# A change to a kernel

A Trainium2 kernel in Tile. Each change is traced through the code before it is run; then its result is given, and at the end why.

## The inputs

From the reference program:

~~~python
D_MODEL = 1024
BATCH = 1
SEQ = 1024
DEPTH = 2
N_MIXERS = 2
N_LRU = (DEPTH + 1) // 2
N_FOX = DEPTH // 2
D_RNN = D_MODEL
LRU_BLOCKS = 16
LRU_BLOCK_DIM = D_RNN // LRU_BLOCKS
CONV_WIDTH = 4
LRU_C = 8.0
N_HEADS = 16
HEAD_DIM = D_MODEL // N_HEADS
Q_BLOCK = 128
D_FF = 4 * D_MODEL
EPS = 1e-6
NEG_INF = -1e30
kernel_name = "hawk_fox_interleaved_trunk"
_drawn_inputs = setup_inputs
def setup_inputs(seed: int = 0) -> dict:
    key = jax.random.key(seed)
    ks = jax.random.split(key, 20)
    f32 = jnp.float32
    nrm = lambda k, shape, fan_in: jax.random.normal(k, shape, f32) * (fan_in ** -0.5)
    a0 = jax.random.uniform(ks[12], (N_LRU, D_RNN), f32, minval=0.9, maxval=0.999)
    return {
        "x": jax.random.normal(ks[0], (BATCH, SEQ, D_MODEL), f32),
        "mix_norm": 1.0 + 0.02 * jax.random.normal(ks[1], (DEPTH, D_MODEL), f32),
        "mlp_norm": 1.0 + 0.02 * jax.random.normal(ks[2], (DEPTH, D_MODEL), f32),
        "mlp_w1": nrm(ks[3], (DEPTH, D_MODEL, D_FF), D_MODEL),
        "mlp_w2": nrm(ks[4], (DEPTH, D_FF, D_MODEL), D_FF),
        "lru_w_in": nrm(ks[5], (N_LRU, D_MODEL, 2 * D_RNN), D_MODEL),
        "lru_conv_w": nrm(ks[6], (N_LRU, CONV_WIDTH, D_RNN), CONV_WIDTH),
        "lru_conv_b": 0.02 * jax.random.normal(ks[7], (N_LRU, D_RNN), f32),
        "lru_w_r": nrm(ks[8], (N_LRU, LRU_BLOCKS, LRU_BLOCK_DIM, LRU_BLOCK_DIM), LRU_BLOCK_DIM),
        "lru_b_r": 0.1 * jax.random.normal(ks[9], (N_LRU, LRU_BLOCKS, LRU_BLOCK_DIM), f32),
        "lru_w_i": nrm(ks[10], (N_LRU, LRU_BLOCKS, LRU_BLOCK_DIM, LRU_BLOCK_DIM), LRU_BLOCK_DIM),
        "lru_b_i": 0.1 * jax.random.normal(ks[11], (N_LRU, LRU_BLOCKS, LRU_BLOCK_DIM), f32),
        "lru_lambda": jnp.log(a0) - jnp.log1p(-a0),
        "lru_w_out": nrm(ks[13], (N_LRU, D_RNN, D_MODEL), D_RNN),
        "fox_w_in": nrm(ks[14], (N_FOX, D_MODEL, 3 * D_MODEL + N_HEADS), D_MODEL),
        "fox_b_f": jax.random.uniform(ks[15], (N_FOX, N_HEADS), f32, minval=1.0, maxval=6.0),
        "fox_q_gain": 1.0 + 0.02 * jax.random.normal(ks[16], (N_FOX, HEAD_DIM), f32),
        "fox_k_gain": 1.0 + 0.02 * jax.random.normal(ks[17], (N_FOX, HEAD_DIM), f32),
        "fox_w_out": nrm(ks[18], (N_FOX, D_MODEL, D_MODEL), D_MODEL),
    }
def setup_inputs(seed=0):
    import zlib
    import numpy as np
    out = dict(_drawn_inputs(seed))
    spreads = {}
    factors = {'mix_norm': 4.195,
     'lru_b_r': 5.683,
     'lru_b_i': 3.745,
     'fox_q_gain': 8.0,
     'fox_k_gain': 8.0,
     'mlp_norm': 3.873}
    for name, (base, spread) in spreads.items():
        noise = np.random.default_rng([zlib.crc32(name.encode()), seed]).standard_normal(out[name].shape)
        drawn = base * np.exp(spread * noise) if base else spread * noise
        out[name] = __import__('jax').numpy.asarray(drawn.astype(out[name].dtype))
    for name, factor in factors.items():
        out[name] = (out[name] * factor).astype(out[name].dtype)
    return out
~~~

## The kernel

This version passes the check below. Parts that the changes do not touch are left out, as marked.

~~~python
# ... lines 1 to 4 stand in the diff
from concourse.masks import make_identity
from concourse._compat import with_exitstack
F32 = mybir.dt.float32
F32R = mybir.dt.float32r
AF = mybir.ActivationFunctionType
ALU = mybir.AluOpType
PSUM = bass.MemoryType.PSUM
DRAM = bass.MemoryType.DRAM
P = 128
# ... lines 14 to 17 left out
def tile_trunk(
    ctx: ExitStack,
# ... lines 20 to 34 left out
    fox_w_in: bass.AP,
# ... lines 36 to 40 left out
):
    nc = tc.nc
    S = x.shape[1]
    D = x.shape[2]
    FF = mlp_w1.shape[2]
    NH = fox_b_f.shape[1]
    HD = D // NH
    HPT = P // HD
    KT = D // P
    TT = S // P
    H = S // 2
    HB = H // P
    NCH = FF // D
    HALVES = (slice(0, H), slice(H, S))
    const = ctx.enter_context(tc.tile_pool(name="const", bufs=1))
    dram = ctx.enter_context(tc.tile_pool(name="dram", bufs=1, space=DRAM))
    def scope(name, side=None):
        return tc.tile_pool(name=name, bufs=1, side=side, reuse_waits="tile")
    now = {}
    psum = ctx.enter_context(tc.tile_pool(name="psum", bufs=1, space=PSUM))
    BANKS = {"pj": (0, 1), "sc": (2, 3), "tp": (4, 5), "mn": (6,), "pv": (7,),
             "out": (0, 1, 2, 3, 6, 7, 4, 5)}
    taken = {}
    def bank(tag):
        if isinstance(tag, str):
# ... lines 66 to 75 stand in the diff
    ones_h = const.tile([P, P], F32R, name="ones_h")
    pcol = const.tile([P, 2 * P], F32, name="pcol")
    sp8 = const.tile([P, 2, KT], F32, name="sp8")
    eps = const.tile([P, 1], F32, name="eps")
    nc.gpsimd.memset(eps, EPS)
    rho = const.tile([P, S], F32, name="rho")
    unit = const.tile([P, 1], F32, name="unit")
    nc.gpsimd.memset(unit, 1.0)
# ... lines 84 to 109 stand in the diff
    def pair_tiles(pool, tag):
        return [
            (
                pool.tile([P, S], F32R, tag=f"{tag}h{k}", name=f"{tag}h{k}"),
                pool.tile([P, S], F32R, tag=f"{tag}l{k}", name=f"{tag}l{k}"),
            )
            for k in range(KT)
        ]
    def gain_split(dst, src, g, sl):
        xh, xl = dst
        nc.scalar.activation(xh[:, sl], src, AF.Identity, scale=g)
        nc.vector.scalar_tensor_tensor(
            xl[:, sl], src, g, xh[:, sl].bitcast(F32), ALU.mult, ALU.subtract
        )
    def sumsq_add(ssq, src, first, hf, tmp):
        acc = ssq[:, HALVES[hf]]
        if first:
            nc.scalar.activation(acc, src, AF.Square)
        else:
            sq = tmp("sq")
            nc.scalar.activation(sq, src, AF.Square)
            nc.gpsimd.tensor_tensor(acc, acc, sq, ALU.add)
    def rsqrt(dst, v, bias, tmp, table):
        t = tmp("rs")
        with tc.issue_after(table):
            nc.scalar.activation(t, v, AF.Ln, bias=bias)
            nc.scalar.activation(dst, t, AF.Exp, scale=-0.5)
        t = tmp("rs")
        nc.scalar.activation(t, dst, AF.Square)
        nc.vector.scalar_tensor_tensor(t, v, bias, t, ALU.add, ALU.mult)
        nc.vector.tensor_scalar(t, t, -0.5, 1.5, ALU.mult, ALU.add)
        nc.vector.tensor_tensor(dst, dst, t, ALU.mult)
    def ln_exp_table():
        return tc.keep_in_program_order(
            nc.scalar.preload_act_table_set("natural_log_exp_and_others")
        )
    def mean_bcast(sq, ones, tmp, tag="mn"):
# ... lines 147 to 159 stand in the diff
            tag = share.get(name, name)
            return pool.tile([P, H], dt, tag=tag, name=f"t_{name}", bufs=bufs.get(tag, 1))
        return tmp
# ... lines 163 to 170 stand in the diff
        tmp = temps(st, sq=2)
        xt = []
        def load_x(hf):
            for t in range(hf * HB, (hf + 1) * HB):
                xt.append(st.tile([P, D], F32, name=f"xt{t}"))
                nc.sync.dma_start(xt[t], x[0, t * P:(t + 1) * P, :])
        prows = []
        for i in range(2):
            prows.append(st.tile([P, P], F32, name=f"prow{i}"))
            nc.vector.memset(prows[i], 0.0)
        n_rows = [0, 0]
        def rows(i, name, *aps):
            cols[name] = i * P + n_rows[i]
            c0 = 0
            for ap in aps:
                n, w = ap.shape
                nc.scalar.dma_start(prows[i][n_rows[i]:n_rows[i] + n, c0:c0 + w], ap)
                c0 += w
            n_rows[i] += n
        def to_columns(i):
            ps = bank("mn")
# ... lines 192 to 199 left out
        first_w = [load_w(lru_w_in[0], 0, c0) for c0 in (D, 0)]
        load_x(1)
        rows(1, "mlp", mlp_norm.rearrange("l (k p) -> (l k) p", p=P))
# ... lines 203 to 210 left out
        nc.vector.memset(cst[:, 0, :], 1.0 / D)
        nc.vector.memset(cst[:, 1, :], 0.0)
        for j in range(HPT):
            hs_ = slice(j * HD, (j + 1) * HD)
            nc.vector.memset(cst[hs_, 1, hs_], 1.0 / HD)
        nc.vector.tensor_copy(ones_d, cst[:, 0, :])
        nc.vector.tensor_copy(ones_h, cst[:, 1, :])
        def lru_rates():
            lam = pcol[:, cols["lam"]:cols["lam"] + KT]
            s1 = st.tile([P, KT], F32, name="s1")
            s2 = st.tile([P, KT], F32, name="s2")
            s3 = st.tile([P, KT], F32, name="s3")
            s4 = st.tile([P, KT], F32, name="s4")
            nc.vector.scalar_tensor_tensor(s1, lam, -1.0, lam, ALU.mult, ALU.min)
            nc.scalar.activation(s1, s1, AF.Sigmoid)
            nc.vector.tensor_scalar(s2, s1, -1.0, 2.0, ALU.mult, ALU.add)
            nc.vector.reciprocal(s2, s2)
            nc.vector.tensor_tensor(s2, s2, s1, ALU.mult)
            nc.vector.tensor_tensor(s3, s2, s2, ALU.mult)
            n_terms = 10
            nc.vector.memset(s4, 2.0 / (2 * n_terms - 1))
            for j in range(n_terms - 2, -1, -1):
                nc.vector.tensor_tensor(s4, s4, s3, ALU.mult)
                nc.vector.tensor_scalar(s4, s4, 1.0, 2.0 / (2 * j + 1), ALU.mult, ALU.add)
            nc.vector.tensor_tensor(s4, s4, s2, ALU.mult)
            nc.vector.tensor_scalar(s1, lam, -1.0, 0.0, ALU.mult, ALU.max)
            nc.vector.tensor_tensor(s4, s4, s1, ALU.add)
            nc.vector.tensor_scalar(sp8[:, 0, :], s4, 8.0, None, ALU.mult)
            nc.vector.tensor_scalar(sp8[:, 1, :], s4, -8.0, None, ALU.mult)
        ssq = st.tile([P, S], F32, name="ssq")
        for hf in range(2):
            sl = HALVES[hf]
            xk = []
            for k in range(KT):
                ps = bank(("tp", "sc", "pv", "tp", "sc")[k % 5])
# ... lines 246 to 250 left out
                gain_split(acts[k], ps, col("mix", k), sl)
                xk.append(st.tile([P, H], F32, tag="xk", name="xk", bufs=2 * KT))
                nc.vector.tensor_copy(xk[k], ps)
                sumsq_add(ssq, xk[k], k == 0, hf, tmp)
                nc.sync.dma_start(x_sp[k][:, sl], xk[k])
            norm_rho(ssq, hf, tmp)
            if hf == 0:
                to_columns(1)
                lru_rates()
        for v, r0 in ((1.0, 0), (-1.0, 4)):
            rows_v = st.tile([NH, 2, S], F32, tag="pm", name="pm", bufs=2)
            nc.gpsimd.memset(rows_v, v)
# ... lines 263 to 283 stand in the diff
            nc.vector.tensor_tensor(t, a, b, ALU.subtract)
            return t
        yield "p1", x11
        yield "p2", x21
        t1 = made(x12, x11)
        yield "p5", t1
        t2 = made(x22, t1)
        yield "p6", t2
        yield "p7", made(x22, x12)
        yield "p3", x22
        yield "p4", made(x21, t2)
    def strassen(nd, load, right, evict, sp, n_s, behind=None):
# ... lines 296 to 310 stand in the diff
                return s2
            if p in ("p5", "p7"):
                return kept[u][0 if p == "p5" else 2]
            if p == "p3":
                a12 = raw(12, u)
                nc.vector.tensor_tensor(a12, a12, kept[u][1], ALU.subtract)
                return a12
            return raw({"p1": 11, "p2": 12, "p4": 22}[p], u)
        def new_banks(n):
            n_sets = 8 // nd
            s = (sets[0] + min(n, n_sets - 1)) % n_sets
            return [bank(s * nd + q) for q in range(nd)]
        banks = {}
        for p in PRODUCTS:
            if p in ("p1", "p2", "p5"):
                banks[p] = new_banks(("p1", "p2", "p5").index(p))
            else:
                banks[p] = banks["p5" if p == "p3" else "p1"]
            fresh = p in ("p1", "p2", "p5")
            for u in range(nu):
                src = left(p, u)
                w = weight_unit(src)
                for ii in range(ni):
                    i = u * ni + ii
                    x = right(p, i)
                    for q in range(nd):
                        c = (ii * nd + q) * P
                        wh, wl = w[:, 0, c:c + P], w[:, 1, c:c + P]
                        ps = banks[p][q]
                        go = dict(skip_group_check=not fresh)
                        nc.tensor.matmul(ps, wh, x[:, 0], start=fresh and i == 0, stop=False, **go)
                        nc.tensor.matmul(ps, wl, x[:, 0], start=False, stop=False, **go)
                        nc.tensor.matmul(ps, wh, x[:, 1], start=False, stop=i == NP - 1, **go)
# ... lines 344 to 347 left out
        sets[0] += min(3, 8 // nd - 1)
    def mixer_out(name, w2d, ys, g0, close):
        tu = ops_st.enter_context(scope(f"tu_{name}"))
        units = {
            p: [
                tu.tile([P, 2, H], F32R, name=f"u{p}{i}") if i < NP - 1 or p == "p1" else None
                for i in range(NP)
# ... lines 355 to 357 left out
        ssq = rho
        order = [i + a * NP for i in range(NP) for a in range(2)]
        ND = 3
        with scope(f"tp_{name}") as tp:
            tmp = temps(tp)
            xs, begun, last = {}, {}, None
            def prepare(i):
                for (a, hf), xd in xs.items():
                    nc.scalar.activation(
                        xd, xd, AF.Identity, scale=col("mlp", g0 + i + a * NP)
                    )
                new = lambda: tp.tile([P, H], F32, tag="t", name="t", bufs=3)
# ... lines 370 to 396 stand in the diff
                if n >= ND:
                    begin(d)
                a, i = divmod(d, NP)
                for hf in range(2):
# ... lines 401 to 407 stand in the diff
                    xs[a, hf] = xd
                if n % 2:
                    if i == NP - 1:
                        close()
                        last = ops_st.enter_context(scope(f"tv_{name}", "right"))
# ... lines 413 to 419 stand in the diff
            def norm():
                for hf in range(2):
                    norm_rho(rho, hf, lambda n, dt=F32: hp.tile(
                        [P, H], dt, tag="t", name=f"t_{n}", bufs=6), hf)
            for g in range(FF // (4 * P)):
                held, h = {}, {}
                def load(blk, u):
                    nh, kh = blk // 10 - 1, blk % 10 - 1
                    r, c = (kh * NP + 2 * u) * P, (4 * g + 2 * nh) * P
                    return w1[r:r + 2 * P, c:c + 2 * P].rearrange("(i p) n -> p i n", p=P)
                def store(p, q, t):
                    nc.sync.dma_start(hid[2 * g + q][PRODUCTS.index(p)], t)
                def hidden(key, q, c, hf):
                    t = hp.tile([P, H], F32, tag="h", name="h", bufs=8)
                    nc.vector.scalar_tensor_tensor(
                        t, c, 0.0, rho[:, HALVES[hf]], ALU.max, ALU.mult
# ... lines 436 to 438 left out
                def evict(p, q, ps):
                    if p in ("p1", "p6", "p5"):
                        held[p, q] = t = hp.tile([P, H], F32, tag="cp", name="cp", bufs=6)
                        nc.scalar.copy(t, ps)
# ... lines 443 to 445 left out
                    else:
                        t = held[{"p2": "p1", "p7": "p5", "p3": "p6"}[p], q]
                        nc.vector.tensor_tensor(t, ps, t, ALU.add)
                        hidden({"p2": 11, "p7": 22, "p3": 12}[p], q, t, p != "p2")
                    if p == "p4":
                        new = lambda: hp.tile([P, H], F32, tag="t", name="t", bufs=6)
                        for o, src in operand_sums(new, *(h[k, q] for k in (11, 12, 21, 22))):
                            store(o, q, src)
                strassen(2, load, lambda p, i: units[p][i], evict, sp, 2, None if g else norm)
        ops_st.close()
        between()
        with scope(f"t{layer}") as tp, scope(f"x{layer}") as xp, scope(f"q{layer}") as sp2:
            xs = [xp.tile([P, S], F32, name=f"x{d}") for d in range(KT)]
            sets[0] = 0
# ... lines 460 to 466 stand in the diff
                    j = NP * ch + u
                    r = (4 * (j // 2) + 2 * kh + j % 2) * P
                    return w2[r:r + P, nh * H:(nh + 1) * H].rearrange("(i p) n -> p i n", p=P)
# ... lines 470 to 476 stand in the diff
                    for n, hf, done in {
                        "p1": ((0, 0, False),), "p2": ((0, 0, True),), "p6": ((0, 1, False),),
                        "p5": ((1, 1, False),), "p7": ((1, 1, True),), "p3": ((0, 1, True),),
                        "p4": ((1, 0, True),),
                    }[p]:
                        d = q + n * NP
                        xd = xs[d][:, HALVES[hf]]
# ... lines 484 to 491 stand in the diff
        with scope("lru") as lp:
            def tmp(name, dt=F32):
                return lp.tile([P, S], dt, tag=name, name=f"l_{name}", bufs=1 + (name == "g"))
            graws = []
            for i in range(2):
                graws.append(lp.tile([P, 2, P], F32, name=f"graw{i}"))
                nc.gpsimd.memset(graws[i], 0.0)
            def gates(c, xc, xch, xcl, g, gh, gl):
                rg, ig = (tmp(bias) for bias in ("br", "bi"))
                for gi, (gt, bias) in enumerate(((rg, "br"), (ig, "bi"))):
                    for sl in HALVES:
                        ps = bank("tp")
# ... lines 504 to 510 left out
                a2 = tmp("a2")
                nc.scalar.activation(a2, rg, AF.Square)
                nc.vector.scalar_tensor_tensor(th, a2, 1.0, th, ALU.add, ALU.mult)
                nc.scalar.activation(th, th, AF.Sqrt)
                nc.gpsimd.tensor_tensor(ig, ig, xc, ALU.mult)
                nc.vector.tensor_tensor(ig, ig, th, ALU.mult)
                hs = tmp("hs")
                nc.vector.tensor_tensor_scan(hs, rg, ig, 0.0, ALU.mult, ALU.add)
                nc.vector.tensor_tensor(g, g, hs, ALU.mult)
                split_to(ys[c][0], ys[c][1], g)
            conv = None
            for c in range(KT):
                wx = load_w(lru_w_in[0], 0, D + c * P) if c else first_w[0]
                graw = graws[c % 2]
                for gi, gw in enumerate((lru_w_r, lru_w_i)):
                    for j in range(HPT):
                        js = slice(j * HD, (j + 1) * HD)
                        nc.sync.dma_start(graw[js, gi, js], gw[0, c * HPT + j])
                wg = load_w(lru_w_in[0], 0, c * P) if c else first_w[1]
                xp = lp.tile([P, 3 + S], F32, tag="xp", name="xp", bufs=1)
                nc.gpsimd.memset(xp[:, 0:3], 0.0)
                for hf in range(2):
                    ps = bank("pj")
                    project(ps, wx, acts, hf)
                    nc.vector.tensor_tensor(
                        xp[:, 3 + hf * H:3 + (hf + 1) * H], ps, rho[:, HALVES[hf]], ALU.mult
# ... lines 537 to 543 left out
                nc.vector.tensor_scalar(
                    xc, xp[:, 0:S], col("cw", c), col("cb", c), ALU.mult, ALU.add
                )
                for j in range(1, 4):
                    nc.vector.scalar_tensor_tensor(
                        xc, xp[:, j:j + S], col("cw", j * KT + c), xc, ALU.mult, ALU.add
# ... lines 550 to 552 left out
                g = tmp("g")
                for hf in range(2):
                    ps = bank("sc")
                    project(ps, wg, acts, hf)
                    nc.vector.tensor_tensor(g[:, HALVES[hf]], ps, rho[:, HALVES[hf]], ALU.mult)
                nc.scalar.activation(g, g, AF.Gelu_apprx_tanh)
# ... lines 559 to 566 stand in the diff
    def operands():
        now["a"] = a_st.enter_context(scope("a1", "right"))
        acts2.extend(pair_tiles(now["a"], "a"))
    def fin0(p, d, hf, xd, tmp):
        sl = HALVES[hf]
        gain_split(acts2[d], xd, col("mix", KT + d), sl)
# ... lines 573 to 583 stand in the diff
        mask = fp.tile([P, H], F32, name="mask")
        nc.gpsimd.memset(mask, 0.0)
        nc.gpsimd.affine_select(
            out=mask[:, H - P:], in_=mask[:, H - P:], compare_op=ALU.is_ge, fill=NEG,
            base=0, pattern=[[-1, P]], channel_multiplier=1,
        )
        gqk = fp.tile([P, 1], F32, name="gqk")
        nc.vector.tensor_copy(gqk, col("qkg"))
        nc.vector.tensor_scalar(gqk[:HD], gqk[:HD], HD ** -0.5, None, ALU.mult)
        table = ln_exp_table().ins
        def head_norm(ps, gain, hf):
            n = tmp("hn")
# ... lines 596 to 624 stand in the diff
                )
                nc.scalar.copy(k1[HD:, sl], n[HD:])
                nc.vector.tensor_tensor(
                    k1[:HD, sl], n[HD:], k1[HD:, sl].bitcast(F32), ALU.subtract
# ... lines 629 to 635 stand in the diff
            def half(hf):
                sl = HALVES[hf]
                ps = bank("pj")
                project(ps, w, acts2, hf)
                vn = tmp("sq")
                nc.vector.tensor_tensor(vn, ps, rho[:, sl], ALU.mult)
                pt = bank("mn")
                for b in range(HB):
                    nc.tensor.transpose(
                        pt[:, b * P:(b + 1) * P], vn[:, b * P:(b + 1) * P], ident
                    )
                src = pt.rearrange("p (b j d) -> p b j d", b=HB, j=HPT)
                for j in range(HPT):
                    vs = V[j][:, hf * HB:(hf + 1) * HB]
                    split_to(vs[:, :, 0, :], vs[:, :, 1, :], src[:, :, j, :])
            return V, half
        def softmax_rows(head, i):
            q1, q2, k1, k2 = head
            w = (i + 1) * P
            qs = slice(i * P, (i + 1) * P)
            E = fp.tile([P, S], F32, tag="E", name="E", bufs=4)
            mx = None
            cuts = [0, w] if w <= H else [0, min(H, w - 2 * P), w]
            for c0, c1 in zip(cuts, cuts[1:]):
                n = c1 - c0
                nn = max(n, 2 * P)
                ps = bank("sc")
                ks = slice(c0, c0 + nn)
                nc.tensor.matmul(ps[:, :nn], q1[:, qs], k1[:, ks], start=True, stop=False)
                nc.tensor.matmul(ps[:, :nn], q2[:, qs], k2[:, ks], start=False, stop=True)
                mc = fp.tile([P, 1], F32, tag="mx", name="mx", bufs=8)
                nc.vector.tensor_tensor_reduce(
                    E[:, c0:c1], ps[:, :n],
                    mask[:, H - n:] if c1 == w else zero.to_broadcast([P, n]),
                    -1.0, BIG if mx is None else mx, ALU.add, ALU.min, mc,
                )
                mx = mc
            den = fp.tile([P, 1], F32, tag="den", name="den", bufs=8)
            with tc.issue_after(table):
                nc.scalar.activation(
                    E[:, :w], E[:, :w], AF.Exp, bias=mx, scale=-1.0, accum_out=den
                )
            rden = fp.tile([P, 1], F32, tag="rden", name="rden", bufs=8)
            nc.vector.reciprocal(rden, den)
            nc.gpsimd.tensor_scalar(E[:, :w], E[:, :w], rden, 1.0, ALU.mult, ALU.mult)
            return E
        def transpose_rows(Es, b2, skip):
            pth = fp.tile([P, 2, 2, P], F32R, tag="pth", name="pth", bufs=PT_BUFS)
            ptl = fp.tile([P, 2, 2, P], F32R, tag="ptl", name="ptl", bufs=PT_BUFS)
            pt = bank("tp")
            for n, (bo, u) in enumerate(((1, 0), (1, 1), (0, 0), (0, 1))):
# ... lines 687 to 691 left out
            c0 = P if skip else 0
# ... lines 693 to 697 left out
            split_to(fh[:, c0:], fl[:, c0:], pt[:, c0:])
            return pth, ptl
        def weigh_values(po, V, pt, b2, first, last):
            for n, bo in enumerate((1, 0)):
                vb = V[:, 2 * b2 + bo].rearrange("p a d -> p (a d)")
                for m, src in enumerate(pt):
                    nc.tensor.matmul(
                        po[:, :2 * P], vb, src[:, n].rearrange("p u q -> p (u q)"),
                        start=first and n == 0 and m == 0, stop=last and n == 1 and m == 1,
                    )
        def put_out(h, g, po):
            lo = fp.tile([HD, 2 * P], F32, tag="lo", name="lo", bufs=2)
            nc.scalar.copy(lo, po[HD:, :2 * P])
            o = fp.tile([HD, 2 * P], F32, tag="o", name="o", bufs=2)
            nc.vector.tensor_tensor(o, po[:HD, :2 * P], lo, ALU.add)
            nc.sync.dma_start(
                o_sp[h // HPT, (h % HPT) * HD:(h % HPT + 1) * HD, g * 2 * P:(g + 1) * 2 * P], o
            )
        os_ = pair_tiles(now["a"], "a")
        def load_out(p):
            for sl in HALVES:
                o = tmp("hn")
                nc.sync.dma_start(o, o_sp[p][:, sl])
                split_to(os_[p][0][:, sl], os_[p][1][:, sl], o)
        heads, vals = {}, {}
        halves = {}
        def decay_rows(h):
# ... lines 725 to 758 stand in the diff
            nc.vector.scalar_tensor_tensor(lf, z, -1.0, z, ALU.mult, ALU.min)
            sig = nc.scalar.activation(lf, lf, AF.Sigmoid)
            with tc.issue_after(sig.ins):
                nc.scalar.activation(lf, lf, AF.Ln, scale=-1.0, bias=1.0)
            t = ln_exp_table().ins
            nc.vector.scalar_tensor_tensor(z, z, 0.0, lf, ALU.min, ALU.add)
            nc.vector.tensor_tensor_scan(
                lf, unit[:NH].to_broadcast([NH, S]), z, 0.0, ALU.mult, ALU.add
            )
            chi, clo = row("chi", F32R)[:NH], row("clo", F32R)[:NH]
            split_to(chi, clo, lf)
            nc.sync.dma_start(c_sp[:, 2], chi.bitcast(F32))
            nc.sync.dma_start(c_sp[:, 3], clo.bitcast(F32))
            return t
        def prepare(h, step):
# ... lines 774 to 785 stand in the diff
                        vals[p], halves["v"] = values(p)
                    halves["v"](hf)
        groups = [(h, g) for h in range(NH) for g in range(TT // 2)]
        rows_of = {}
        def scores(i):
            if i < len(groups):
                h, g = groups[i]
                rows_of[i] = [softmax_rows(heads[h], 2 * g + u) for u in range(2)]
        waiting = None
        def finish(w):
            if w is not None:
                h, g, b2, po, pt = w
# ... lines 798 to 817 stand in the diff
                    load_out(p)
            scores(i + 1)
            Es = rows_of.pop(i)
            po = bank("pv")
            for b2 in range(g + 1):
                pt = transpose_rows(Es, b2, b2 == g)
                finish(waiting)
# ... lines 825 to 831 stand in the diff
        late.append((d, hf, xd))
        if p not in ("p3", "p4"):
            return
        while late:
            d, hf, xd = late.pop(0)
            ps = bank(d % 4)
            for b in range(HB):
                nc.tensor.transpose(ps[:, b * P:(b + 1) * P], xd[:, b * P:(b + 1) * P], ident)
            y = tmp("sq")
            nc.scalar.copy(y, ps)
            nc.sync.dma_start(
# ... lines 843 to 849 stand in the diff
    "fox_b_f", "fox_q_gain", "fox_k_gain", "fox_w_out",
]
def kernel(**inputs):
    import numpy as _np
    import concourse.bacc as _bacc
    import concourse.tile as _tile
    from concourse import mybir as _mybir
    from concourse.bass_utils import run_bass_kernel_spmd as _run
    nc = _bacc.Bacc("TRN2", target_bir_lowering=False, num_devices=1)
    arrays, args = {}, []
    for name in _INS:
        a = _np.ascontiguousarray(inputs[name])
        arrays[f"in_{name}_dram"] = a
        args.append(
            nc.dram_tensor(
                f"in_{name}_dram", a.shape, _mybir.dt.from_np(a.dtype), kind="ExternalInput"
            ).ap()
        )
    shape = tuple(inputs["x"].shape)
    args.append(nc.dram_tensor("out_0_dram", shape, F32, kind="ExternalOutput").ap())
# ... lines 870 to 873 left out
~~~

## The check

Each version is built for the chip and then run in the instruction-level simulator with its race detector on. The run must end, and the outputs must be finite and agree with the reference within bounds. A version can fail by a data race, a semaphore race, a deadlock, NaN or inf, wrong values, a read of memory that it has not written, or a refusal by the build. The simulator fills memory that was never written with NaN and refuses most reads of bytes that still belong to an earlier tile. Tile gives a tile its slot at its first write; tiles of one tag take their slots in the order in which the code first writes them, while other ready work may be reordered; a deadlock over slots is found when the kernel is built. The race detector takes semaphore waits and drains, with what follows from them, as order. Queue order serves between TensorE's matmuls and transposes, except in the row-tile case below; on another engine it does not order a compute instruction's write after an earlier compute instruction's read, whatever the distance. It also counts as data races, when nothing orders them, two engines on one PSUM bank and 32-partition quadrant, reads included; two matmuls from different row tiles of one tiling mode into one bank and quadrant; and two Pool instructions in which different Q7 cores both read or both write the same 16 partitions, the cores being counted from each operand's start partition. A wait on an engine's compute instruction covers its earlier compute instructions. Most reads of SBUF or PSUM bytes last written under another tensor's name are refused, padding included.

## Change 1, to the kernel above

~~~diff
--- before.py
+++ after.py
@@ -1,4 +1,4 @@
-from contextlib import ExitStack, contextmanager
+from contextlib import ExitStack
 import concourse.bass as bass
 import concourse.tile as tile
 from concourse import mybir
@@ -66,10 +66,6 @@
             n = taken[tag] = taken.get(tag, -1) + 1
             tag = BANKS[tag][n % len(BANKS[tag])]
         return psum.tile([P, H], F32, tag=f"b{tag}", name=f"ps_b{tag}", bufs=1)
-    @contextmanager
-    def weights(name):
-        with scope(f"w_{name}") as now["w"]:
-            yield
     ident = const.tile([P, P], F32, name="ident")
     make_identity(nc, ident)
     ones_d = const.tile([P, P], F32R, name="ones_d")
@@ -84,26 +80,46 @@
     x_sp = dram.tile([KT, P, S], F32, name="x_sp")
     o_sp = dram.tile([KT, P, S], F32, name="o_sp")
     c_sp = dram.tile([NH, 6, S], F32, name="c_sp")
-    def split_w(raw):
-        wh = now["w"].tile([P, KT, P], F32R, tag="wh", name="wh", bufs=2)
-        wl = now["w"].tile([P, KT, P], F32R, tag="wl", name="wl", bufs=2)
-        nc.scalar.copy(wh, raw)
-        nc.gpsimd.tensor_tensor(wl, raw, wh.bitcast(F32), ALU.subtract)
-        return wh, wl
-    def load_w(w2d, r0, c0):
-        raw = now["w"].tile([P, KT, P], F32, tag="raw", name="raw", bufs=2)
-        nc.sync.dma_start(
-            raw, w2d[r0:r0 + D, c0:c0 + P].rearrange("(k p) n -> p k n", p=P)
-        )
-        return split_w(raw)
-    def project(ps, w, acts, hf):
-        wh, wl = w
-        sl = HALVES[hf]
-        n = len(acts)
-        for k, (xh, xl) in enumerate(acts):
-            nc.tensor.matmul(ps, wh[:, k, :], xh[:, sl], start=k == 0, stop=False)
-            nc.tensor.matmul(ps, wl[:, k, :], xh[:, sl], start=False, stop=False)
-            nc.tensor.matmul(ps, wh[:, k, :], xl[:, sl], start=False, stop=k == n - 1)
+    turn = [0]
+    def raw_unit(src, pool=None, bufs=4):
+        t = (pool or wpool).tile([P, H], F32, tag="raw", name="wraw", bufs=bufs)
+        nc.sync.dma_start(t.rearrange("p (i n) -> p i n", n=src.shape[2]), src)
+        return t
+    def split_unit(src, hl, sub=None):
+        nc.scalar.copy(hl[:, 0], src)
+        (sub or nc.vector).tensor_tensor(hl[:, 1], src, hl[:, 0].bitcast(F32), ALU.subtract)
+        return hl
+    def weight_unit(src, shared=True):
+        turn[0] += 1
+        eng = nc.vector if shared and turn[0] % 7 in (1, 3, 5) else nc.gpsimd
+        hl = wpool.tile([P, 2, H], F32R, tag="whl", name="whl", bufs=4)
+        return split_unit(src, hl, eng)
+    def load_w(w2d, r0, *c0s, shared=False):
+        n = P // len(c0s)
+        ws = []
+        for u in range(2):
+            r = r0 + u * KT // 2 * P
+            if len(c0s) == 1:
+                t = raw_unit(
+                    w2d[r:r + H, c0s[0]:c0s[0] + P].rearrange("(k p) n -> p k n", p=P)
+                )
+            else:
+                t = wpool.tile([P, H], F32, tag="raw", name="wraw", bufs=4)
+                for j, c0 in enumerate(c0s):
+                    nc.sync.dma_start(
+                        t.rearrange("p (k j n) -> p k j n", j=len(c0s), n=n)[:, :, j],
+                        w2d[r:r + H, c0:c0 + n].rearrange("(k p) n -> p k n", p=P),
+                    )
+            ws.append(weight_unit(t, shared))
+        return ws
+    def project(ps, ws, acts, hf, ks=range(KT)):
+        for k in ks:
+            w, c = ws[k // (KT // 2)], k % (KT // 2) * P
+            wh, wl = w[:, 0, c:c + P], w[:, 1, c:c + P]
+            xh, xl = (a[:, HALVES[hf]] for a in acts[k])
+            nc.tensor.matmul(ps, wh, xh, start=k == 0, stop=False)
+            nc.tensor.matmul(ps, wl, xh, start=False, stop=False)
+            nc.tensor.matmul(ps, wh, xl, start=False, stop=k == KT - 1)
     def split_to(hi, lo, src):
         nc.scalar.copy(hi, src)
         nc.vector.tensor_tensor(lo, src, hi.bitcast(F32), ALU.subtract)
@@ -147,13 +163,15 @@
         sh = tmp("sh", F32R)
         sl = tmp("sl", F32R)
         split_to(sh, sl, sq)
-        ps = bank(tag)
-        nc.tensor.matmul(ps, ones, sh, start=True, stop=False)
-        nc.tensor.matmul(ps, ones, sl, start=False, stop=True)
-        return ps
+        def sums():
+            ps = bank(tag)
+            tc.keep_in_program_order(nc.tensor.matmul(ps, ones, sh, start=True, stop=False))
+            nc.tensor.matmul(ps, ones, sl, start=False, stop=True)
+            return ps
+        return sums
     def norm_rho(ssq, hf, tmp, tag="mn"):
         sl = HALVES[hf]
-        ps = mean_bcast(ssq[:, sl], ones_d, tmp, tag)
+        ps = mean_bcast(ssq[:, sl], ones_d, tmp, tag)()
         rsqrt(rho[:, sl], ps, eps, tmp, ln_exp_table().ins)
     def temps(pool, share={}, **bufs):
         def tmp(name, dt=F32):
@@ -163,8 +181,8 @@
     cols = {}
     nc.scalar.preload_act_table_set("natural_log_exp_and_others")
     ops_st = ctx.enter_context(ExitStack())
+    wpool = ctx.enter_context(scope("w"))
     first_st = ctx.enter_context(ExitStack())
-    first_st.enter_context(weights("first"))
     apool = first_st.enter_context(scope("a0"))
     acts = pair_tiles(apool, "a")
     with scope("start") as st:
@@ -263,21 +281,7 @@
             nc.scalar.dma_start(c_sp[:, r0:r0 + 2], rows_v)
     PRODUCTS = ("p1", "p2", "p6", "p5", "p7", "p3", "p4")
     NP = KT // 2
-    turn, sets = [0], [0]
-    def split_unit(pool, tag, bufs, src, sub=None, hl=None):
-        if hl is None:
-            hl = pool.tile([P, 2, H], F32R, tag=tag, name=tag, bufs=bufs)
-        nc.scalar.copy(hl[:, 0], src)
-        (sub or nc.vector).tensor_tensor(hl[:, 1], src, hl[:, 0].bitcast(F32), ALU.subtract)
-        return hl
-    def raw_unit(src):
-        t = now["w"].tile([P, H], F32, tag="raw", name="wraw", bufs=6)
-        nc.sync.dma_start(t.rearrange("p (i n) -> p i n", n=src.shape[2]), src)
-        return t
-    def weight_unit(src):
-        turn[0] += 1
-        eng = nc.gpsimd if turn[0] % 7 in (0, 2, 4, 6) else nc.vector
-        return split_unit(now["w"], "whl", 5, src, eng)
+    sets = [0]
     def operand_sums(tile, x11, x12, x21, x22):
         def made(a, b):
             t = tile()
@@ -296,15 +300,15 @@
         ni = 4 // nd
         nu = NP // ni
         kept = {}
-        def raw(blk, u):
-            return raw_unit(load(blk, u))
+        def raw(blk, u, *where):
+            return raw_unit(load(blk, u), *where)
         def total(tag, a, b, op):
             t = sp.tile([P, H], F32, tag=tag, name=tag, bufs=n_s)
             nc.vector.tensor_tensor(t, a, b, op)
             return t
         def left(p, u):
             if p == "p6":
-                a21, a22, a11 = raw(21, u), raw(22, u), raw(11, u)
+                a21, a22, a11 = (raw(blk, u, sp, 4) for blk in (21, 22, 11))
                 s1 = total("s1", a21, a22, ALU.add)
                 s2 = total("s2", s1, a11, ALU.subtract)
                 kept[u] = s1, s2, total("s3", a11, a21, ALU.subtract)
@@ -370,27 +374,13 @@
                 for p, src in operand_sums(new, xs[0, 0], xs[0, 1], xs[1, 0], xs[1, 1]):
                     if units[p][i] is None:
                         units[p][i] = last.tile([P, 2, H], F32R, name=f"u{p}{i}")
-                    split_unit(None, None, None, src, hl=units[p][i])
+                    split_unit(src, units[p][i])
             def begin(d):
-                ws = []
-                for u in range(2):
-                    r = u * NP * P
-                    ws.append(weight_unit(raw_unit(
-                        w2d[r:r + NP * P, d * P:(d + 1) * P].rearrange("(k p) n -> p k n", p=P)
-                    )))
+                ws = load_w(w2d, 0, d * P, shared=True)
                 ps = [bank("out") for hf in range(2)]
                 begun[d] = ws, ps
                 for hf in range(2):
-                    out_part(d, hf, range(KT - 1))
-            def out_part(d, hf, ks):
-                ws, ps = begun[d]
-                for k in ks:
-                    w, c = ws[k // NP], k % NP * P
-                    wh, wl = w[:, 0, c:c + P], w[:, 1, c:c + P]
-                    yh, yl = (y[:, HALVES[hf]] for y in ys[k])
-                    nc.tensor.matmul(ps[hf], wh, yh, start=k == 0, stop=False)
-                    nc.tensor.matmul(ps[hf], wl, yh, start=False, stop=False)
-                    nc.tensor.matmul(ps[hf], wh, yl, start=False, stop=k == KT - 1)
+                    project(ps[hf], ws, ys, hf, range(KT - 1))
             for d in order[:ND]:
                 begin(d)
             for n, d in enumerate(order):
@@ -401,7 +391,7 @@
                     sl = HALVES[hf]
                     xd = tp.tile([P, H], F32, tag="x", name="x", bufs=4)
                     nc.sync.dma_start(xd, x_sp[d][:, sl])
-                    out_part(d, hf, [KT - 1])
+                    project(begun[d][1][hf], begun[d][0], ys, hf, [KT - 1])
                     nc.vector.tensor_tensor(xd, begun[d][1][hf], xd, ALU.add)
                     nc.sync.dma_start(x_sp[d][:, sl], xd)
                     sumsq_add(ssq, xd, d == 0, hf, tmp)
@@ -413,7 +403,7 @@
                     prepare(i)
         return units
     hid = [dram.tile([7, P, H], F32, name=f"hid{j}") for j in range(FF // (2 * P))]
-    def mlp(layer, units, final, between, after):
+    def mlp(layer, units, final, between):
         w1, w2 = mlp_w1[layer], mlp_w2[layer]
         with scope(f"s{layer}") as sp, scope(f"h{layer}") as hp:
             sets[0] = 1
@@ -460,7 +450,7 @@
             def load_x(n, hf):
                 for d in range(n * NP, (n + 1) * NP):
                     nc.sync.dma_start(xs[d][:, HALVES[hf]], x_sp[d][:, HALVES[hf]])
-            tmp = temps(xp, {"sh": "sq", "sl": "sq", "rs": "sq"}, sq=3)
+            tmp = temps(xp, sq=3)
             for ch in range(NCH):
                 def load(blk, u):
                     nh, kh = blk // 10 - 1, blk % 10 - 1
@@ -470,7 +460,7 @@
                 def right(p, i):
                     t = tp.tile([P, H], F32, tag="traw", name="traw", bufs=6)
                     nc.sync.dma_start(t, hid[NP * ch + i][PRODUCTS.index(p)])
-                    return split_unit(tp, "thl", 6, t)
+                    return split_unit(t, tp.tile([P, 2, H], F32R, tag="thl", name="thl", bufs=6))
                 def evict(p, q, ps):
                     if ch == q == 0 and p in ("p1", "p2", "p6", "p7"):
                         load_x(*{"p1": (0, 0), "p2": (0, 1), "p6": (1, 1), "p7": (1, 0)}[p])
@@ -484,8 +474,6 @@
                         nc.vector.tensor_tensor(xd, ps, xd, ALU.add)
                         if done and ch == NCH - 1:
                             final(p, d, hf, xd, tmp)
-                    if p == "p3" and q == 3 and ch == NCH - 1:
-                        after(tmp)
                 strassen(4, load, right, evict, sp2, 4)
     with ExitStack() as ys_st:
         ys = pair_tiles(ys_st.enter_context(scope("ys", "right")), "b")
@@ -559,8 +547,6 @@
                 conv = c, xc, xch, xcl, g, gh, gl
             gates(*conv)
         first_st.close()
-        mw_st = ctx.enter_context(ExitStack())
-        mw_st.enter_context(weights("m0"))
         units = mixer_out("b0", lru_w_out[0], ys, 0, ys_st.close)
     a_st = ctx.enter_context(ExitStack())
     acts2, begun = [], set()
@@ -573,11 +559,10 @@
         sumsq_add(rho, xd, hf not in begun, hf, tmp)
         begun.add(hf)
         nc.sync.dma_start(x_sp[d][:, sl], xd)
-    mlp(0, units, fin0, operands, lambda tmp: norm_rho(rho, 1, tmp, 2))
-    mw_st.close()
+    mlp(0, units, fin0, operands)
     PT_BUFS = 3
-    PREP_AT = (0, 1, 3)
-    with weights("fox"), scope("fox") as fp:
+    PREP_AT = (0, 1, 2, 3)
+    with scope("fox") as fp:
         tmp = temps(fp, {"rs": "sh", "hf": "sl"}, hn=2, sq=2, sh=2)
         zero = fp.tile([P, 1], F32, name="zero")
         nc.gpsimd.memset(zero, 0.0)
@@ -596,29 +581,30 @@
             nc.vector.tensor_tensor(n, ps, rho[:, HALVES[hf]], ALU.mult)
             sq = tmp("sq")
             nc.scalar.activation(sq, n, AF.Square)
-            f = tmp("hf")
-            pm = mean_bcast(sq, ones_h, tmp)
-            rsqrt(f, pm, eps, tmp, table)
-            nc.vector.scalar_tensor_tensor(n, n, gain, f, ALU.mult, ALU.mult)
-            return n
+            sums = mean_bcast(sq, ones_h, tmp)
+            def rest():
+                pm = sums()
+                f = tmp("hf")
+                rsqrt(f, pm, eps, tmp, table)
+                nc.vector.scalar_tensor_tensor(n, n, gain, f, ALU.mult, ALU.mult)
+                return n
+            return rest
         def query_key(h):
-            raw = now["w"].tile([P, KT, P], F32, tag="raw", name="raw", bufs=2)
-            for j in range(2):
-                c0 = j * D + h * HD
-                nc.sync.dma_start(
-                    raw[:, :, j * HD:(j + 1) * HD],
-                    fox_w_in[0][:, c0:c0 + HD].rearrange("(k p) n -> p k n", p=P),
-                )
-            w = split_w(raw)
+            w = load_w(fox_w_in[0], 0, h * HD, D + h * HD)
             q1, q2, k1, k2 = (
                 fp.tile([np_, S], F32R, tag=n, name=n, bufs=3)
                 for n, np_ in (("q1", P), ("q2", HD + 4), ("k1", P), ("k2", HD + 4))
             )
-            def half(hf):
-                sl = HALVES[hf]
+            rest = {}
+            def begin(hf, between=None):
                 ps = bank("pj")
                 project(ps, w, acts2, hf)
-                n = head_norm(ps, gqk, hf)
+                if between:
+                    between(hf)
+                rest[hf] = head_norm(ps, gqk, hf)
+            def end(hf):
+                sl = HALVES[hf]
+                n = rest[hf]()
                 nc.scalar.copy(q1[:HD, sl], n[:HD])
                 nc.vector.tensor_tensor(
                     q2[:HD, sl], n[:HD], q1[:HD, sl].bitcast(F32), ALU.subtract
@@ -629,7 +615,7 @@
                 )
                 nc.sync.dma_start(q1[HD:, sl].bitcast(F32), q1[:HD, sl].bitcast(F32))
                 nc.sync.dma_start(k2[:HD, sl].bitcast(F32), k1[HD:, sl].bitcast(F32))
-            return (q1, q2, k1, k2), half
+            return (q1, q2, k1, k2), begin, end
         def values(p):
             w = load_w(fox_w_in[0], 0, 2 * D + p * P)
             V = [fp.tile([P, TT, 2, HD], F32R, tag="v", name="v", bufs=4) for j in range(HPT)]
@@ -725,34 +711,35 @@
             _, q2, _, k2 = heads[h]
             nc.sync.dma_start(q2[HD:, :].bitcast(F32), c_sp[h, 2:6])
             nc.sync.dma_start(k2[HD:, :].bitcast(F32), c_sp[h, 0:4])
+        def row(name, dt=F32):
+            return fp.tile([P, S], dt, tag="E", name=name, bufs=4)
         def decay():
-            raw = now["w"].tile([P, KT, P], F32, tag="raw", name="raw", bufs=2)
+            Q = 32
+            M = Q + NH
+            raw = row("raw")[:, :KT * M].rearrange("p (k m) -> p k m", m=M)
             nc.vector.memset(raw, 0.0)
             nc.sync.dma_start(
                 raw[:, :, :NH], fox_w_in[0][:, 3 * D:].rearrange("(k p) n -> p k n", p=P)
             )
-            Q = 32
-            w = now["w"].tile([P, KT, P], F32R, tag="wh", name="wf", bufs=2)
+            w = row("wf", F32R)[:, :KT * M].rearrange("p (k m) -> p k m", m=M)
             nc.scalar.copy(w, raw)
             nc.gpsimd.tensor_tensor(
-                w[:, :, Q:Q + NH], raw[:, :, :NH], w[:, :, :NH].bitcast(F32), ALU.subtract
+                w[:, :, Q:M], raw[:, :, :NH], w[:, :, :NH].bitcast(F32), ALU.subtract
             )
-            def row(name, dt=F32):
-                return fp.tile([P, S], dt, tag="E", name=name, bufs=4)
             z = row("z")[:NH]
             for hf in (1, 0):
-                if hf == 0:
-                    norm_rho(rho, 0, tmp)
                 sl = HALVES[hf]
                 ps = bank("pj")
                 for k, a2 in enumerate(acts2):
                     for m in range(2):
                         nc.tensor.matmul(
-                            ps, w[:, k, :], a2[m][:, sl],
+                            ps[:M], w[:, k, :], a2[m][:, sl],
                             start=k == 0 and m == 0, stop=k == KT - 1 and m == 1,
                         )
-                nc.scalar.copy(z[:, sl], ps[Q:Q + NH])
+                nc.scalar.copy(z[:, sl], ps[Q:M])
                 nc.vector.tensor_tensor(z[:, sl], ps[:NH], z[:, sl], ALU.add)
+            return z
+        def decay_sums(z):
             nc.vector.tensor_tensor(z, z, rho[:NH], ALU.mult)
             nc.vector.tensor_scalar(z, z, 1.0, col("bf")[:NH], ALU.mult, ALU.add)
             lf = row("lf")[:NH]
@@ -774,12 +761,16 @@
             if h >= NH:
                 return
             if step == 0:
-                heads[h], halves["qk"] = query_key(h)
+                heads[h], halves["begin"], halves["end"] = query_key(h)
                 if h > 1:
                     decay_rows(h)
-            if step < 2:
-                halves["qk"](step)
-            else:
+            if step == 0:
+                halves["begin"](0)
+            if step == 1:
+                halves["begin"](1, lambda hf: halves["end"](0))
+            if step == 2:
+                halves["end"](1)
+            if step > 2:
                 p, hf = divmod(h + 1, HPT)
                 if p < NH // HPT:
                     if hf == 0:
@@ -798,20 +789,25 @@
                 weigh_values(po, vals[h // HPT][h % HPT], pt, b2, b2 == 0, b2 == g)
                 if b2 == g:
                     put_out(h, g, po)
-        heads[0], first_qk = query_key(0)
-        first_qk(1)
-        table = decay()
-        first_qk(0)
+        heads[0], first_qk, end_qk = query_key(0)
+        rho_of = lambda hf: norm_rho(rho, hf, tmp)
+        first_qk(1, rho_of)
+        z = decay()
+        end_qk(1)
+        first_qk(0, rho_of)
+        table = decay_sums(z)
         vals[0], first_v = values(0)
-        for hf in range(2):
-            first_v(hf)
-        for hf in range(2):
-            prepare(1, hf)
-            decay_rows(hf)
+        first_v(0)
+        end_qk(0)
+        first_v(1)
+        for step in range(3):
+            prepare(1, step)
+        for h in range(2):
+            decay_rows(h)
         scores(0)
         for i, (h, g) in enumerate(groups):
-            for step in range(3):
-                if g == PREP_AT[step] and (h > 0 or step == 2):
+            for step in range(len(PREP_AT)):
+                if g == PREP_AT[step] and (h > 0 or step == 3):
                     prepare(h + 1, step)
             if h == NH - 1 and g == 1:
                 for p in range(KT - 1):
@@ -825,7 +821,6 @@
                 waiting = (h, g, b2, po, pt)
         finish(waiting)
         load_out(KT - 1)
-    mw_st.enter_context(weights("m1"))
     units = mixer_out("b1", fox_w_out[0], os_, KT, a_st.close)
     late = []
     def fin1(p, d, hf, xd, tmp):
@@ -843,7 +838,7 @@
                 out[0, HALVES[hf], d * P:(d + 1) * P].rearrange("(b p) n -> p b n", p=P),
                 y.rearrange("p (b n) -> p b n", b=HB),
             )
-    mlp(1, units, fin1, lambda: None, lambda tmp: None)
+    mlp(1, units, fin1, lambda: None)
 _INS = [
     "x", "mix_norm", "mlp_norm", "mlp_w1", "mlp_w2", "lru_w_in", "lru_conv_w", "lru_conv_b",
     "lru_w_r", "lru_b_r", "lru_w_i", "lru_b_i", "lru_lambda", "lru_w_out", "fox_w_in",
~~~

### Trace

1. The diff in order.
- The `contextmanager` import and `weights` are removed.
- `split_w`, the old `load_w` and the old `project` go. `raw_unit`, `split_unit`, `weight_unit`, a two-unit `load_w` and `project(..., ks)` come in, using pool `w` with tag `raw` (4 × 2 KiB) and tag `whl` (4 × 4 KiB).
- `mean_bcast` returns a deferred `sums`, whose first matmul is kept in program order.
- `wpool` is opened once, on `ctx`, before `first_st`.
- Strassen's p6 raws move to pool `sp`, tag `raw`, 4 slots.
- `mixer_out` uses `load_w` and `project`.
- `mlp` loses `after`.
- In fox, `head_norm` and `query_key` split into begin and end, `PREP_AT` gets four entries, `decay` uses E rows with M = 48, and the opening order changes.

2. Names. `project` reads `HALVES` and `KT`, both set before it. `raw_unit` reads `wpool`, set before the first `load_w`. `turn` moves up and `sets = [0]` stays. Both `mlp` calls drop one argument, as the definition does. Every printed use of `now["w"]` is gone.

3. Shapes in `load_w`. `u * KT // 2 * P` gives 0 and 512, and `H` is 512 rows. One column start gives a source [128, 4, 128], and `raw_unit` views 512 as i=4, n=128. Two starts give n=64, the view (k j n) = 4·2·64, and each DMA writes [128, 4, 64]; the pair fills all 512 columns before the split. `project` takes `ws[k // 4]` at column `k % 4 * 128`: k=0 is unit 0 column 0, k=5 is unit 1 column 128, k=7 is unit 1 column 384. These match the row blocks.

4. Space per partition. The old `first` and `fox` pools held raw 8 + wh 8 + wl 8 = 24 KiB; the new pool holds 8 + 16 = 24. In the MLP the old pool held 6·2 + 5·4 = 32; now it is 24 plus 8 in `sp`, again 32. In `mixer_out` 32 becomes 24. No phase grows from this. The pool opens before `a0` and closes with `ctx`, so later left-side pools nest above it.

5. Can four `whl` slots lock `mixer_out`? Three `begin` calls write T0 to T5. T0, T2 and T4 serve only k = 0..3, so they end inside their own `begin`. T1, T3 and T5 wait for `[KT - 1]`. T4 takes T0's slot and T5 can take T2's, leaving three held. Even if T5 were tied to T1's slot, that slot's last reader is d0's k=7 matmul, which needs T1, `ys[7]` and its own bank, nothing of T5's, so it can be scheduled first. From n=3 on, `begin(d)` runs with all earlier units finished.

6. The same tag in LRU. `first_w` fills four slots. At c=1 `wx` needs the two slots of c=0's `wx`, whose projections come earlier in the code; `wg` likewise. The last trip, c=7, has the same pattern.

7. The same tag in fox, taken as a ring. Q0 holds 0,1; V0 2,3; Q1 0,1 after `first_qk(0, rho_of)`; V1 2,3 at h=0, g=3, held until h=1, g=3. Q2 takes 0,1 at h=1, g=0. Q3 takes 2,3 at h=2, g=0, after V1 ended. V2 takes 0,1 and Q4 takes 2,3. No first write waits on a later reader.

8. Does deferring `sums` strand `sl`, which has one slot shared with `hf`? In `first_qk(1, rho_of)` the order is project, `norm_rho` (its `sl` read by its matmul at once), then `head_norm`, which leaves one `sh` and the `sl` pending. `decay` uses neither tag. `end_qk(1)` issues the matmuls first, and only then is `f` written to `sl`. `first_qk(0, rho_of)` repeats this; `decay_sums` and `first_v(0)` touch E, sq and v only. In the loop, step 1 calls `end(0)` through `between` before the second `head_norm`. At most one pair is pending, so two `sh` slots serve the `rs` tiles too.

9. The in-order matmul: program order for these tags is workable by steps 6 to 8, and bank `mn` is taken inside `sums()`, not held across the delay. `norm_rho` calls the returned function at once with `()`.

10. Was `rho` half 1 normalised in the removed `after`? Now `between(hf)` runs `norm_rho(rho, hf, tmp)` before `head_norm` multiplies by `rho[:, HALVES[hf]]`, half 1 first, then half 0. `decay` stops at the raw logits; `decay_sums(z)` multiplies by `rho[:NH]` after both halves. `first_v` comes later still. Each half is normalised exactly once.

11. `decay`. KT·M = 8·48 = 384 of 1024 columns. `memset(raw)` writes all 384, the DMA overwrites 16 per block, `scalar.copy(w, raw)` writes all of `w`, and GpSimd fills 32..47. Each matmul reads 48 written columns and writes `ps[:48]`; the reads are `ps[32:48]` and `ps[:16]`. The start partition 32 is a quadrant edge. The PSUM page of the Trainium skill says a starting matmul clears the bank over the quadrants it writes, here 0 and 1, and the first matmul has `start`. Partitions 48 to 63 are never read, and the next `pj` user starts anew.

12. E rows: raw, wf, z, lf fill four slots. `chi` takes raw's, finished with the GpSimd subtract; `clo` takes wf's, finished with the decay matmuls. z spans `first_qk(0, rho_of)`, which uses no E tile.

13. Strassen p6: three raws per u in `sp`'s four slots, read by the `total` calls that follow. The s tags keep their counts. `weight_unit` still picks Vector for turn % 7 in 1, 3, 5, the same split as before.

14. Schedule. `prepare(h+1, ...)` at g = 0, 1, 2 completes q and k; `scores` for the next head runs at g=3 after the prepare loop. `prepare(1, 3)` gives divmod(2, 2) = (1, 0), then `prepare(2, 3)` gives (1, 1), before head 2's values. For heads 0 and 1 `decay_rows` comes before `scores(0)`; later heads get it at step 0.

15. Activation tables. `head_norm`'s `rest` reads `table` when called: the first one in `end_qk(1)`, the new one in `end_qk(0)`. The edges only add order, so values do not depend on it.

16. Weighing: no step left a fault standing. The riskiest new access is the delayed read of `sh` and `sl` by `sums`, closed by `pm = sums()` standing before `f = tmp("hf")`. Second is the four-slot `whl` tag in `mixer_out`, closed by `range(KT - 1)` releasing each first unit. The forecast is that the version passes; what doubt remains lies in builder rules for the 48-column stationary operand and the kept matmul.

Verdict before the run: it passes the check (chance of passing: 87 in 100).

### Result

The version passed the check. It also gave the right result on a Trainium2 chip.

## Why change 1 passed

A near version deadlocked:

~~~text
DeadlockException: Deadlock detected!
Tile ps_b6_8642 (needed by I-8643, InstMatmult from kernel.py::168) is waiting for a slot of tag 'b6' of pool 'psum' (bufs=1); all of that tag's slots are held by ps_b6_8623.
Tile t_hf_8626 (needed by I-8629, InstActivation from kernel.py::152) is waiting for a slot of tag 'sl' of pool 'fox' (bufs=1); all of that tag's slots are held by t_sl_8620.
Tile t_hn_9035 (needed by I-9036, InstTensorTensor from kernel.py::581) is waiting for a slot of tag 'hn' of pool 'fox' (bufs=2); all of that tag's slots are held by t_hn_8582, t_hn_8615.
[cut]
~~~

From that version to this one:

~~~diff
--- before.py
+++ after.py
@@ -765,8 +765,10 @@
                 if h > 1:
                     decay_rows(h)
-            if step < 2:
-                halves["begin"](step)
-            if step in (1, 2):
-                halves["end"](step - 1)
+            if step == 0:
+                halves["begin"](0)
+            if step == 1:
+                halves["begin"](1, lambda hf: halves["end"](0))
+            if step == 2:
+                halves["end"](1)
             if step > 2:
                 p, hf = divmod(h + 1, HPT)
@@ -805,5 +807,5 @@
         scores(0)
         for i, (h, g) in enumerate(groups):
-            for step in range(4):
+            for step in range(len(PREP_AT)):
                 if g == PREP_AT[step] and (h > 0 or step == 3):
                     prepare(h + 1, step)
~~~

The risky place is the second half of a head's query/key norm. In `temps(fp, {"rs": "sh", "hf": "sl"}, hn=2, sq=2, sh=2)` the tag `sl` has one slot, shared with `hf`, and `BANKS` gives `mn` one bank, 6. The near version called `halves["begin"](step)` for half 1 before `halves["end"](0)`, so half 1's `sl` was written ahead of half 0's `hf`.

The message fits a cycle; the assignment to halves is likely, read from the id order. `t_hf_8626` (half 0) waits for the slot of `t_sl_8620` (half 1). That is freed by half 1's matmuls, whose I-8643 waits for bank `b6`. Bank `b6` is held by `ps_b6_8623`, half 0's mean, until `rsqrt` reads it again in `scalar_tensor_tensor(t, v, bias, t, ...)`, after the activation that writes `hf`. The `hn` wait looks like a consequence.

The passing version runs `halves["begin"](1, lambda hf: halves["end"](0))`. `between(hf)` stands before `rest[hf] = head_norm(...)`, so half 0 takes `hf` and frees bank 6 before half 1 writes `sl`. The slot counts come from the code and the message, one for `sl` and one for `b6`; that a tag's tiles are first written in the order of the code is stated under the check. `range(len(PREP_AT))` is still 4 and changes nothing.

The trace in hindsight. Step 8 decided it: step 1 "calls `end(0)` through `between` before the second `head_norm`", so at most one pair is pending.

Step 16 is false where it says the delayed read is "closed by `pm = sums()` standing before `f = tmp("hf")`". The differing lines leave that order alone, and the near version still deadlocked, so it does not suffice; the `between` call is what closes it. Step 9 correctly has bank `mn` taken inside `sums()`, but the bank stays held through `rsqrt`, which is half of the cycle.

The recounts hold: 24 and 32 KiB in step 4, the ring in step 7, 384 columns and 48 partitions in step 11. The pass settles step 16's doubts about the 48-column operand and the kept matmul.

To carry over. When a norm is split into a begin and an end, list what is pending between them on each one-slot tag and one-bank tag. Check that the earlier half's end is written before the later half's begin first writes the tag the two share.
